# A change to a kernel

A Trainium2 kernel in Tile. Each change is traced through the code before it is run; then its result is given, and at the end why.

## The inputs

From the reference program:

~~~python
D_MODEL = 1024
BATCH = 1
SEQ = 256
DEPTH = 2
N_A_LAYERS = DEPTH // 2
N_B_LAYERS = DEPTH - N_A_LAYERS
POOL_WINDOWS = (2, 4, 8, 16)
N_POOL_GROUPS = len(POOL_WINDOWS)
POOL_GROUP = D_MODEL // N_POOL_GROUPS
HEAD_DIM = 64
N_HEADS = D_MODEL // HEAD_DIM
MOBA_BLOCK = 256
MOBA_TOPK = 3
Q_BLOCK = 128
NUM_BUCKETS = 32
MAX_DISTANCE = 128
D_FF = -(-8 * D_MODEL // (3 * 256)) * 256
EPS = 1e-6
DEPTH_2 = 1
CTX_LEN = 256
GRID_W = 64
HG_HEADS = 4
HG_DK = 128
HG_DV = 128
HG_KEY_WIDTH = HG_HEADS * HG_DK
HG_WIDTH = HG_HEADS * HG_DV
HG_CHUNK = 16
CM_CHUNK = 128
CM_GROUPS = 4
CM_WIDTH = 512
CM_GROUP_DIM = CM_WIDTH // CM_GROUPS
ROWS_PER_CHUNK = CM_CHUNK // GRID_W
SPLIT_IDX = (HG_KEY_WIDTH, 2 * HG_KEY_WIDTH, 3 * HG_KEY_WIDTH, 3 * HG_KEY_WIDTH + HG_WIDTH,
             3 * HG_KEY_WIDTH + 2 * HG_WIDTH, 3 * HG_KEY_WIDTH + 2 * HG_WIDTH + 2 * CM_WIDTH)
D_IN = 3 * HG_KEY_WIDTH + 2 * HG_WIDTH + 2 * CM_WIDTH + 2 * D_MODEL
N_EXPERTS = 64
TOP_K = 8
def setup_inputs(seed=0):
    out = dict(first_inputs(seed))
    for name, value in second_inputs(seed + 1).items():
        if name != "x":
            out[name + "_2"] = value
    return out
def setup_inputs(seed=0):
    import zlib
    import numpy as np
    out = dict(_drawn_inputs(seed))
    spreads = {}
    factors = {'ctx_2': 4.952,
     'c_ctx_2': 5.013,
     'g_post_ffn_2': 4.032,
     'lb_logits_2': 6.733,
     'g_hgrn_out_2': 2.775,
     'cm_ln_b_2': 5.651}
    for name, (base, spread) in spreads.items():
        noise = np.random.default_rng([zlib.crc32(name.encode()), seed]).standard_normal(out[name].shape)
        drawn = base * np.exp(spread * noise) if base else spread * noise
        out[name] = jnp.asarray(drawn.astype(out[name].dtype))
    for name, factor in factors.items():
        out[name] = (out[name] * factor).astype(out[name].dtype)
    return out
~~~

## The kernel

This version passes the check below. Parts that the changes do not touch are left out, as marked.

~~~python
from contextlib import ExitStack
import numpy as np
import concourse.bass as bass
import concourse.tile as tile
from concourse import mybir
from concourse.bass import ds
F32 = mybir.dt.float32
F32R = mybir.dt.float32r
BF = mybir.dt.bfloat16
I32 = mybir.dt.int32
AF = mybir.ActivationFunctionType
ALU = mybir.AluOpType
AX = mybir.AxisListType
ET = mybir.EngineType
PSUM = bass.MemoryType.PSUM
DRAM = bass.MemoryType.DRAM
D = 1024
T = 256
NF = 22
TAIL = 2
EPS = 1e-6
BIG = 1.0e30
N_EX = 64
CAP = 64
NLIST = 32
NEX = 11
NEX2 = 8
NFIX = 8
UNITS = "FFFFSSMHMSMMHMSMMHMSMMMHSMMM"
ROOM = {"F": (2, 64), "H": (1, 128), "M": (2, 64), "S": (4, 32)}
NUNIT = len(UNITS)
def column_plan():
    count = {k: UNITS.count(k) * ROOM[k][0] for k in "HMS"}
    assert sum(count.values()) == N_EX - NFIX and 2 * UNITS[:NFIX // 2].count("F") == NFIX
    at = {"H": 0, "M": count["H"], "S": count["H"] + count["M"]}
    cols, first = [], []
    for k in UNITS[NFIX // 2:]:
        first.append(len(cols))
        for _ in range(ROOM[k][0]):
            cols.extend((at[k], s) for s in range(0, ROOM[k][1], 64))
            at[k] += 1
    return cols, first, count["H"], count["H"] + count["M"]
COLS, FIRST_COL, RANK_M, RANK_S = column_plan()
NCOL = len(COLS)
CTX_UNITS = [(n, b) for n in ("cff", "cfb", "chi") for b in range(4)]
CTX_0 = 7
CTX_AT = list(range(CTX_0, CTX_0 + 8))
def weight_plan():
    plan = []
    def ffn(l):
        for fb in range(NF):
            plan.extend([("gate", l, fb), ("up", l, fb)])
            if 0 <= fb - 1 < NF - TAIL:
                plan.append(("down", l, fb - 1))
            if l == 1 and fb in CTX_AT:
                plan.append(CTX_UNITS[CTX_AT.index(fb)])
        plan.extend(("down", l, f) for f in range(NF - TAIL, NF))
    ffn(0)
    for n in ("k", "v", "q", "o"):
        plan.extend((n, b) for b in range(8))
    ffn(1)
    plan.extend(CTX_UNITS[len(CTX_AT):])
    for n, k in (("ff", 4), ("fb", 4), ("hq", 4), ("hi", 4), ("cv", 4), ("cu", 4), ("hg", 4), ("ga", 8), ("gb", 8)):
        plan.extend((n, b) for b in range(k))
    for b in range(4):
        plan.extend([("wa", b), ("wb", b)])
    plan.extend(("out", b) for b in range(8))
    return plan
PLAN = weight_plan()
GB_LOADS = (0, 0, 1, 1, 1, 3, 2, 2)
MERGE_LOADS = (2, 3, 3, 3, 4, 4, 4, 5)
OUT_LOADS = (5, 5, 6, 6)
GU_AT = (4, 1, 1, 6)
POOL_FILLS, O_FILLS = ((), ((0, 0),), ((0, 1),)), ((), ((9, 0), (9, 1)), ())
F0_FILLS = (((6, 0), (6, 1)), ((7, 0), (7, 1)), ())
F0_SPLITS = (None, None, 0)
POOL_SPLITS = (0, None, 1)
O_SPLITS = (None, None, 0)
O_TAIL = 2
AH2 = 1
FIRST = (3, 3)
DOWN_AHEAD = (0, 1)
LAST_AHEAD = (0, 2)
HALF_FIRST = (2, 0)
NWARM, PM_ACT = 6, 2
MC_AT, LN_AT = (1, 3)
ADA_AT = ((10, (2, 2, 4)), (8, (12, 13, 15)), (11, (16, 17, 18)))
# ... lines 88 to 94 stand in the diff
        self.nland, self.nsplit, self.ahead, self.dahead = nland, nsplit, ahead, dahead
        self.nd = self.ns = self.nu = 0
        self.landed, self.split, self.lo = {}, {}, None
    def loads(self, upto):
        while self.nd <= min(upto, len(PLAN) - 1):
            t = self.pool.tile([128, 1024], F32, tag="land", bufs=self.nland, name="wland")
            self.K.nc.sync.dma_start(out=t, in_=self.src[self.nd])
            self.landed[self.nd] = t
            self.nd += 1
    def splits(self, upto):
        nc = self.K.nc
        while self.ns <= min(upto, len(PLAN) - 1):
            self.loads(self.ns + self.dahead)
            t = self.landed.pop(self.ns)
            h = self.pool.tile([128, 1024], F32R, tag="hi", bufs=self.nsplit, name="whi")
            l = self.pool.tile([128, 1024], F32R, tag="lo", bufs=self.nsplit, name="wlo")
            nc.scalar.copy(h, t)
            late = self.ns - PLAN.index(("ff", 0))
            eng = self.lo or (nc.vector if late < 0 or LO_PARTS[late] == "v" else nc.gpsimd)
            eng.tensor_tensor(l, t, h, op=ALU.subtract)
            self.split[self.ns] = (h, l)
            self.ns += 1
    def get(self, spec, ahead=None):
        assert PLAN[self.nu] == spec, (PLAN[self.nu], spec)
        self.splits(self.nu + (self.ahead if ahead is None else ahead))
        r = self.split.pop(self.nu)
        self.nu += 1
        return r
class Kern:
    def __init__(self, tc, A, dbg=None):
        self.tc, self.nc, self.A, self.dbg = tc, tc.nc, A, dbg
    def dump(self, name, ap):
        if self.dbg is not None and name in self.dbg:
            self.nc.sync.dma_start(out=self.A["dbg_" + name], in_=ap)
    def psw(self, shape=(128, 512)):
        return self.ps.tile(list(shape), F32, tag="w", bufs=2, name="pw")
    def pst(self, shape=(128, 512)):
        return self.ps.tile(list(shape), F32, tag="t", bufs=2, name="pt")
    def psa(self, shape=(128, 512)):
        return self.ps.tile(list(shape), F32, tag="acc", bufs=4, name="pa")
    def small(self, shape, tag, bufs, dt=F32):
        return self.per.tile(list(shape), dt, tag=tag, bufs=bufs, name=tag)
    def row(self, src, at, n, queue=None):
        t = self.per.tile([128, n], F32, tag="grow", bufs=3, name="row")
        (queue or self.nc.gpsimd).dma_start(out=t, in_=bass.AP(tensor=src.tensor, offset=src.offset + at, ap=[[0, 128], [1, n]]))
        return t
    def hT(self):
        t = self.per.tile([128, 2, 8, 256], F32R, tag="h16", name="hT")
        return t[:, 0], t[:, 1]
    def warm(self, func):
        self.nc.scalar.activation(self.small([128, 1], "warm", 2), self.eps, func)
    def square(self, src, ss):
        junk = self.small([128, 512], "junk", 1, BF)
        self.nc.scalar.activation(junk, src, AF.Square, accum_out=ss)
    def squares(self, src, ss):
        for h in range(2):
            self.square(src[h] if isinstance(src, list) else src[:, 512 * h:512 * h + 512], ss[:, h:h + 1])
    def new_ss(self):
        return [self.small([128, 2], "ss", 8) for _ in range(2)]
    def share(self, ss, n):
        self.nc.vector.tensor_scalar(ss[:, 0:1], ss[:, 0:1], 1.0 / n, EPS, op0=ALU.mult, op1=ALU.add)
    def rstd(self, ss, n, shared=False):
        if not shared:
            self.share(ss, n)
        return self.root(ss[:, 1:2], ss[:, 0:1], n)
    def root(self, v, b, n):
        nc = self.nc
        r = self.small([128, 1], "r", 8)
# ... lines 163 to 170 stand in the diff
            P.tensor_tensor(t, y, y, op=ALU.mult)
            P.tensor_tensor(t, t, v, op=ALU.mult)
            P.tensor_scalar(t, t, -0.5, 1.5, op0=ALU.mult, op1=ALU.add)
            P.tensor_tensor(y, y, t, op=ALU.mult)
    def scaled(self, src, r, g, h, sh=None, eng=None):
        nc = self.nc
        sl = slice(512 * h, 512 * h + 512)
        hx = self.small([128, 512], "hx", 3)
        nc.vector.scalar_tensor_tensor(hx, src[:, sl], r, g[:, sl], op0=ALU.mult, op1=ALU.mult)
        if sh is not None:
            (eng or nc.vector).tensor_tensor(hx, hx, sh[:, sl], op=ALU.add)
        return hx
    def t4(self, hx, c, h, dst):
        self.t4_parts(self.t4_flip(hx), c, h, dst)
    def t4_flip(self, hx, psum=None):
        pt = (psum or self.pst)([128, 4, 128])
        for k in range(4):
            self.nc.tensor.transpose(pt[:, k, :], hx[:, 128 * k:128 * k + 128], self.ident)
        return pt
    def t4_parts(self, pt, c, h, dst):
        hi, lo = dst
        o = (slice(None), slice(4 * h, 4 * h + 4), slice(128 * c, 128 * c + 128))
        self.nc.scalar.copy(hi[o], pt)
        self.nc.vector.tensor_tensor(lo[o], pt, hi[o], op=ALU.subtract)
    def fm(self, out, w, act, nk=8, off=0):
        wh, wl = w
        ah, al = act
        for p, (a, b) in enumerate(((wh, ah), (wl, ah), (wh, al))):
            for k in range(nk):
                o = off + 128 * k
                self.nc.tensor.matmul(out, a[:, o:o + 128], b[:, k, :], start=(p == 0 and k == 0),
                                      stop=(p == 2 and k == nk - 1))
    def tm(self, out, act, k, c, w, lo, n, first, last):
        wh, wl = w
        ah, al = act
        cs = slice(128 * c, 128 * c + 128)
        for p, (a, b) in enumerate(((ah, wh), (ah, wl), (al, wh))):
            self.nc.tensor.matmul(out, a[:, k, cs], b[:, lo:lo + n], start=(first and p == 0), stop=(last and p == 2))
    def rows_product(self, nm, act, n_units, tail=TAIL):
        acc = [[self.psa() for _ in range(2)] for _ in range(2)]
        head, at, ws = n_units - tail, [0], {}
        def step():
            b = at[0]
            if b < head:
                w = self.ws.get((nm, b))
                for c in range(2):
                    for nb in range(2):
                        self.tm(acc[c][nb], act, b, c, w, 512 * nb, 512, b == 0, False)
                at[0] += 1
            return b < head
        def rest(c, nb):
            for b in range(head, n_units):
                if b not in ws:
                    ws[b] = self.ws.get((nm, b), n_units - b)
            for b, w in ws.items():
                self.tm(acc[c][nb], act, b, c, w, 512 * nb, 512, False, b == n_units - 1)
            return acc[c][nb]
        return step, rest
    def boundary(self, rest, res, sums, root, half, hT, fills, ahead=1):
        self.ws.lo = self.nc.gpsimd
        hx, pt, late = {}, {}, []
        def flip(c, h):
            pt[c, h] = self.t4_flip(hx[c, h], self.psa if c else None)
        def parts(c, h):
            self.t4_parts(pt[c, h], c, h, hT)
        for nb in range(2):
            res(0, nb, rest(0, nb))
            sums(0, nb)
        acc = [rest(1, nb) for nb in range(2)]
        res(1, 0, acc[0])
        if ahead > 1:
            self.ws.splits(self.ws.nu + ahead - AH2)
        r = root(0)
        sums(1, 0)
        m = HALF_FIRST[len(fills[1])]
        for h in range(m):
            hx[0, h] = half(0, h, r)
        res(1, 1, acc[1])
        sums(1, 1)
        self.ws.splits(self.ws.nu + ahead)
# ... lines 251 to 267 left out
        self.ws.lo = None
        self.late = [lambda r=r: self.ada_post(*r) for r in late if r is not None]
    def boundary_early(self, rest, res, sums, root, half, hT, fills, splits):
        hx, pt = {}, {}
        def ahead(i):
            if splits[i] is not None:
                self.ws.splits(self.ws.nu + splits[i])
# ... lines 275 to 277 left out
        self.ws.lo = self.nc.gpsimd
# ... lines 279 to 309 left out
        self.ws.lo = None
# ... lines 311 to 332 left out
            self.per = per = ctx.enter_context(tc.tile_pool(name="per", bufs=1))
# ... lines 334 to 347 left out
                wp = ws_ctx.enter_context(tc.tile_pool(name="wp", bufs=1, side="left"))
# ... lines 349 to 379 left out
        at = 32 * (nb % 2)
# ... lines 381 to 413 left out
        at = {0: 1, 1: 0, 2: 4, 3: 5, 4: 6, 5: 7}[kind]
# ... lines 415 to 531 left out
    def ffn(self, l, inside):
# ... lines 533 to 536 left out
        for fb in range(NF):
# ... lines 538 to 540 left out
            if fb == NF - 1:
                self.ws.splits(self.ws.nu + LAST_AHEAD[l])
# ... lines 543 to 555 left out
        self.ws.lo = self.nc.gpsimd
        ws = [self.ws.get(("down", l, f), NF - f + DOWN_AHEAD[l]) for f in range(NF - TAIL, NF)]
# ... lines 558 to 600 left out
        slots = [0, 1, 3, 4, 7, 10, 13, 14, 16, 17, 18, 19, 20, 21]
# ... lines 602 to 728 left out
        self.ws.lo = nc.gpsimd
# ... lines 730 to 750 left out
    def second_ffn(self, p):
# ... lines 752 to 759 left out
        vv = [p.tile([128, 512], F32, tag="cv%d" % c, name="cv") for c in range(2)]
# ... lines 761 to 778 left out
        cs, cv = self.new_ss(), self.small([128, 3, 2], "cv", 1)
        def stats(c):
            self.squares(cx[:, c, :], cs[c])
            nc.vector.tensor_tensor(cv[:, 0, c:c + 1], cs[c][:, 0:1], cs[c][:, 1:2], op=ALU.add)
        def roots():
            nc.vector.tensor_scalar(cv[:, 0], cv[:, 0], 1.0 / 1024, EPS, op0=ALU.mult, op1=ALU.add)
            self.newton_rsqrt(cv[:, 0], cv[:, 1], cv[:, 2])
            cr.update((c, cv[:, 1, c:c + 1]) for c in range(2))
# ... lines 787 to 793 left out
        def unit(i, ahead=None):
            nm, b = CTX_UNITS[i]
# ... lines 796 to 798 left out
            w = self.ws.get((nm, b), ahead)
# ... lines 800 to 812 left out
        for nb, at in ADA_AT:
# ... lines 814 to 865 left out
        def root(c):
            V = nc.vector
            self.share(ss[c], 1024)
            t = self.small([128, 1], "r", 8)
            V.tensor_scalar(t, ss[c][:, 1:2], 1.0 / 1024, ss[c][:, 0:1], op0=ALU.mult, op1=ALU.add)
            V.tensor_scalar(t, t, EPS, None, op0=ALU.mult)
            V.scalar_tensor_tensor(t, sf[c][:, 0:1], 1.0 / 1024, t, op0=ALU.mult, op1=ALU.add)
# ... lines 873 to 877 left out
        self.boundary(rest, res, sums, root, lambda c, h, r: self.scaled(x[:, c, :], r, G1, h, sh1), self.hin, (
            [lambda: unit(first, 1), lambda: unit(first + 1, 0)],
            [lambda: unit(first + 2, 1)],
            [lambda: unit(first + 3, 0), lambda: self.ws.splits(self.ws.nu + 1)], [states]), 3)
# ... lines 882 to 884 left out
        self.dump("Sctx", self.S)
    def tile8(self, shape, dt=F32):
        return self.ep.tile(list(shape), dt, tag="ex", bufs=NEX, name="ex")
    def tile_ex(self):
        n = self.nex % (NEX + NEX2)
        self.nex += 1
        if n >= NEX:
            return self.ep2.tile([128, 2048], F32, tag="ex2", bufs=NEX2, name="ex2")
        return self.tile8([128, 2048])
    def mixer(self):
        nc, A = self.nc, self.A
        hT = self.hin
        mc = self.tile8([128, 2048])
        cs = mc[:, 0:1280].rearrange("p (a b) -> p a b", a=10)
        wst = mc[:, 1280:1792].rearrange("p (a b) -> p a b", a=4)
        gout = mc[:, 1792:1920]
        lb = self.tile8([128, 2, 2, 512])
        self.load_lb(lb)
        ln, bst = self.small([128, 1024], "grow", 3), self.small([128, 512], "grow", 3)
        lng, lnb = ln[:, 0:512], ln[:, 512:1024]
        def constants(nm, b):
            if b == MC_AT:
                nc.sync.dma_start(out=mc[:, 0:1920], in_=A["mcst"])
            if b == LN_AT:
                for t, src in ((lng, A["cm_ln_g"]), (lnb, A["cm_ln_b"]), (bst, A["bspat"])):
                    nc.sync.dma_start(out=t, in_=bass.AP(tensor=src.tensor, offset=src.offset, ap=[[0, 128], [1, 512]]))
        post_row = lambda i: self.row(self.rows, 1024 * i, 1024)
        def tmproj(nm, each=lambda nm, b: None):
            zs = [self.psa() for _ in range(2)]
            for b in range(4):
                w = self.ws.get((nm, b))
                for c in range(2):
                    for j in range(2):
                        self.tm(zs[c], hT, 2 * b + j, c, w, 512 * j, 512, b == 0 and j == 0, b == 3 and j == 1)
                each(nm, b)
            return zs
        kf = {}
        kft = [self.tile8([128, 2, 2, 512]) for _ in range(2)]
        def logs(d):
            for c in range(2):
                nc.scalar.activation(kf[d, c][1], kf[d, c][1], AF.Ln)
        for d, nm in enumerate(("ff", "fb")):
            zs = tmproj(nm, constants if d == 0 else lambda nm, b: None)
            self.later()
            for c in range(2):
                kf[d, c] = self.gates(zs[c], lb, d, kft[d][:, c])
            if d == 1:
                logs(0)
                logs(1)
        self.dump("kf", kf[0, 0][0])
        self.dump("lff", kf[0, 0][1])
        qv = self.tile8([128, 2, 1024])
        qT, vt = qv[:, 0].rearrange("p (h t) -> p h t", h=4), qv[:, 1].rearrange("p (c n) -> p c n", c=2)
        sgg = self.tile8([128, 2, 512])
        for b in range(4):
            ps = self.psa([128, 256])
            self.fm(ps, self.ws.get(("hq", b)), hT)
            self.silu2(qT[:, b, :], ps)
        vu = self.tile8([128, 2, 1024])
        vln, uT = vu[:, 0].rearrange("p (c n) -> p c n", c=2), vu[:, 1].rearrange("p (h t) -> p h t", h=4)
        def branches():
            po = yield from self.hgrn(kf, qT, vt, cs)
            bmT = self.tile8([128, 2, 4, 256], F32R)
            for c in range(2):
                ps = self.pst([128, 4, 128])
                for g in range(4):
                    nc.tensor.matmul(ps[:, g, :], vln[:, c, 128 * g:128 * g + 128], wst[:, g, :], start=True, stop=True)
                sl = slice(128 * c, 128 * c + 128)
                b32 = self.scratch().rearrange("p (g t) -> p g t", g=4)
                nc.vector.tensor_tensor(b32, ps, bst.rearrange("p (g t) -> p g t", g=4), op=ALU.add)
                nc.vector.scalar_tensor_tensor(b32, uT[:, :, sl], 0.25, b32, op0=ALU.mult, op1=ALU.mult)
                nc.scalar.copy(bmT[:, 0, :, sl], b32)
                nc.gpsimd.tensor_tensor(bmT[:, 1, :, sl], b32, bmT[:, 0, :, sl], op=ALU.subtract)
                yield
            aT = self.tile8([128, 2, 4, 256], F32R)
            aT = (aT[:, 0], aT[:, 1])
            sq = self.tile8([128, 2, 4, 128])
            v8 = self.small([128, 3, 8], "v8", 1)
            for c in range(2):
                o = po[c].rearrange("p (h d) -> p h d", h=4)
# ... lines 965 to 971 stand in the diff
            a = sq.rearrange("p c h d -> p c (h d)")
            for c in range(2):
                o = po[c].rearrange("p (h d) -> p h d", h=4)
                nc.vector.tensor_tensor(sq[:, c], o, v8[:, 1, 4 * c:4 * c + 4, None].to_broadcast([128, 4, 128]),
                                        op=ALU.mult)
                nc.vector.tensor_tensor(a[:, c], a[:, c], sgg[:, c, :], op=ALU.mult)
                yield
                self.t4(a[:, c], c, 0, aT)
            self.dump("a0", a[:, 0])
            return (bmT[:, 0], bmT[:, 1]), aT
        side = branches()
        state = {}
        def step():
            if "done" not in state:
                try:
                    next(side)
# ... lines 988 to 993 stand in the diff
        zs = tmproj("hi", steps)
        for c in range(2):
            nc.scalar.copy(vt[:, c, :], zs[c])
        zv = tmproj("cv", steps)
        st = self.small([128, 2, 6], "bn", 1)
        mv = self.small([128, 2, 2], "mv", 1)
        rr = self.small([128, 2, 2], "rr", 1)
        def gate_values(i):
            if i < 2:
                self.gelu2(zv[i], vln[:, i, :])
                nc.vector.bn_stats(st[:, i, :], vln[:, i, :])
                nc.vector.bn_aggr(mv[:, i, :], st[:, i, :])
            if i == 2:
                nc.vector.tensor_scalar(mv[:, :, 1], mv[:, :, 1], 0.25, EPS, op0=ALU.mult, op1=ALU.add)
                self.newton_rsqrt(mv[:, :, 1], rr[:, 0, :], rr[:, 1, :])
            if i == 3:
                nc.vector.tensor_scalar(rr[:, 0, :], rr[:, 0, :], 0.5, None, op0=ALU.mult)
            if 3 <= i < 5:
# ... lines 1012 to 1027 stand in the diff
            v4 = sgg[:, c, :].rearrange("p (h d) -> p h d", h=4)
            nc.gpsimd.tensor_tensor(v4, v4, gout[:, None, :].to_broadcast([128, 4, 128]), op=ALU.mult)
        sig = {}
        for nm in ("ga", "gb"):
            sig[nm] = self.tile8([128, 8, 256])
            if nm == "gb":
                self.ex, self.nload, self.nex = {}, 0, 4
                self.yg = self.tile8([128, 2, 1024])
                self.wsh = [self.tile8([128, 2048]) for _ in range(3)]
            for b in range(8):
# ... lines 1038 to 1046 stand in the diff
            step()
        bmT, aT = state["done"]
        self.post_rows = GP1, sh2, G2
        self.yT = yT = self.hT()
        for b in range(8):
            self.loads(MERGE_LOADS[b])
            if b % 2 == 0:
                wa, wb = self.ws.get(("wa", b // 2)), self.ws.get(("wb", b // 2))
            off = 512 * (b % 2)
            ps = self.psa() if b in (1, 3, 5) else self.psw()
            self.fm(ps[:, 256:512], wb, bmT, 4, off)
            self.fm(ps[:, 0:256], wa, aT, 4, off)
            yy = self.scratch().rearrange("p (a t) -> p a t", a=2)
            y1, y2 = yy[:, 0], yy[:, 1]
            nc.vector.scalar_tensor_tensor(y2, sig["gb"][:, b, :], 1.0, ps[:, 256:512], op0=ALU.add, op1=ALU.mult)
            nc.vector.scalar_tensor_tensor(y1, sig["ga"][:, b, :], 1.0, ps[:, 0:256], op0=ALU.add, op1=ALU.mult)
            nc.vector.tensor_tensor(y1, y1, y2, op=ALU.add)
            nc.scalar.copy(yT[0][:, b, :], y1)
            nc.gpsimd.tensor_tensor(yT[1][:, b, :], y1, yT[0][:, b, :], op=ALU.subtract)
    def scratch(self):
        return self.small([128, 512], "hx", 3)
    def silu2(self, dst, z):
        self.nc.scalar.activation(dst, z, AF.Tanh, scale=0.5)
        self.nc.vector.scalar_tensor_tensor(dst, dst, 1.0, z, op0=ALU.add, op1=ALU.mult)
    def gelu2(self, z, dst=None):
        nc = self.nc
        t = self.scratch()[:, 0:z.shape[-1]]
        dst = t if dst is None else dst
        nc.scalar.activation(t, z, AF.Square)
        nc.vector.tensor_scalar(t, t, 0.044715, 1.0, op0=ALU.mult, op1=ALU.add)
        nc.vector.tensor_tensor(t, t, z, op=ALU.mult)
        nc.scalar.activation(t, t, AF.Tanh, scale=0.7978845608028654)
        nc.vector.scalar_tensor_tensor(dst, t, 1.0, z, op0=ALU.add, op1=ALU.mult)
        return dst
    def hgrn(self, kf, qT, vt, cs):
        nc = self.nc
        po, first = None, [True, True]
        kq = []
        for _ in range(2):
            t = self.tile8([128, 2, 4, 256])
            nc.gpsimd.memset(t, 0.0)
            kq.append((t[:, 0], t[:, 1]))
        bk = self.tile8([128, 2, 4, 256])
        b, kT = bk[:, 0], bk[:, 1]
        at = self.tile8([128, 2, 4, 256])
        turn = [0]
        flat = lambda t: t.rearrange("p h t -> p (h t)")
        blk = lambda t, L: flat(t).rearrange("p (m l) -> p m l", l=L)
        def pair():
            turn[0] += 1
            return kq[turn[0] % 2]
        for d in range(2):
            u16 = cs[:, d, :]
            masks = [cs[:, 2 + 4 * d + i, :] for i in range(4)]
            src, tgt = (0, 1) if d == 0 else (1, 0)
            for c in range(2):
                sl = slice(128 * c, 128 * c + 128)
                ps = self.pst([128, 4, 128])
                for h in range(4):
                    nc.tensor.matmul(ps[:, h, :], kf[d, c][1][:, 128 * h:128 * h + 128], u16, start=True, stop=True)
                nc.scalar.copy(b[:, :, sl], ps)
                ps = self.pst([128, 4, 128])
# ... lines 1109 to 1114 stand in the diff
                K, Q = pair()
                nc.vector.tensor_tensor(blk(Q, 16), blk(b, 16), blk(b, 16)[:, :, mid:mid + 1].to_broadcast([128, 64, 16]),
                                        op=ALU.subtract)
                nc.scalar.activation(K, Q, AF.Exp, scale=-1.0)
                nc.scalar.activation(Q, Q, AF.Exp)
                nc.vector.tensor_tensor(K, kT, K, op=ALU.mult)
                nc.vector.tensor_tensor(Q, qT, Q, op=ALU.mult)
                return K, Q
            def level(L):
                v = lambda t: flat(t).rearrange("p (m two l) -> p m two l", two=2, l=L)
                M = 512 // L
                lst = L - 1 if d == 0 else 0
                tot = v(b)[:, :, src, lst:lst + 1].to_broadcast([128, M, L])
                K, Q = pair()
                Ks, Qt = v(K)[:, :, src, :], v(Q)[:, :, tgt, :]
                nc.vector.tensor_tensor(Ks, tot, v(b)[:, :, src, :], op=ALU.subtract)
                nc.scalar.activation(Qt, v(b)[:, :, tgt, :], AF.Exp)
                nc.scalar.activation(Ks, Ks, AF.Exp)
                nc.vector.tensor_tensor(v(b)[:, :, tgt, :], v(b)[:, :, tgt, :], tot, op=ALU.add)
                nc.vector.tensor_tensor(Qt, v(qT)[:, :, tgt, :], Qt, op=ALU.mult)
                nc.vector.tensor_tensor(Ks, v(kT)[:, :, src, :], Ks, op=ALU.mult)
                return K, Q
            def prod(KQ, m):
                K, Q = KQ
                for c in range(2):
                    sl = slice(128 * c, 128 * c + 128)
                    ps = self.pst([128, 4, 128])
                    for h in range(4):
                        nc.tensor.matmul(ps[:, h, :], K[:, h, sl], Q[:, h, sl], start=True, stop=True)
                    nc.vector.copy_predicated(at[:, c, :, sl],
                                              m[:, None, :].to_broadcast([128, 4, 128]).bitcast(I32), ps)
            def across(KQ):
                K, Q = KQ
                ps = self.pst([128, 4, 128])
                ss, tt = slice(128 * src, 128 * src + 128), slice(128 * tgt, 128 * tgt + 128)
                for h in range(4):
                    nc.tensor.matmul(ps[:, h, :], K[:, h, ss], Q[:, h, tt], start=True, stop=True)
                nc.scalar.copy(at[:, src, :, tt], ps)
            prev = near()
            yield
            for i, L in enumerate((16, 32, 64, 128)):
                cur = level(L)
                yield
                prod(prev, masks[i])
                prev = cur
            e1 = pair()[1]
            nc.scalar.activation(e1, b, AF.Exp)
            nc.vector.tensor_tensor(e1, qT, e1, op=ALU.mult)
            yield
            across(prev)
            yield
            if po is None:
                po = [self.psa() for _ in range(2)]
            for c in range(2):
                sl = slice(128 * c, 128 * c + 128)
                for h in range(4):
                    hs = slice(128 * h, 128 * h + 128)
                    terms = [(at[:, c, h, sl], vt[:, c, hs]), (e1[:, h, sl], self.S[:, d, h, :])]
                    if c == tgt:
                        terms.append((at[:, src, h, sl], vt[:, src, hs]))
                    for j, (l, r) in enumerate(terms):
                        nc.tensor.matmul(po[c][:, hs], l, r, start=first[c],
                                         stop=(d == 1 and h == 3 and j == len(terms) - 1), skip_group_check=True)
                        first[c] = False
            yield
        return po
    def post(self, ctx, ws_ctx):
        nc, x = self.nc, self.x
        V = nc.vector
        GP1, sh2, G2 = self.post_rows
        ss, sx = self.new_ss(), self.new_ss()
        step, rest = self.rows_product("out", self.yT, 8, 4)
        yg = self.yg
        for n in OUT_LOADS:
            step()
            self.loads(n)
        while step():
            pass
        self.warm(AF.Sqrt)
        self.h2 = h2 = self.per.tile([128, 2, 2, 1024], F32R, tag="h16", name="h2")
# ... lines 1195 to 1204 left out
        self.at = self.small([128, 128], "lower", 1)
# ... lines 1206 to 1208 left out
        def gain(c, nb, acc):
            V.tensor_tensor(yg[:, c, hs[nb]], acc, GP1[:, hs[nb]], op=ALU.mult)
        def resid(c, h, r, eng):
            sl = hs[h]
            V.scalar_tensor_tensor(x[:, c, sl], yg[:, c, sl], r, x[:, c, sl], op0=ALU.mult, op1=ALU.add)
            eng.tensor_tensor(yg[:, c, sl], x[:, c, sl], G2[:, sl], op=ALU.mult)
        def sqx(c, h):
            self.square(x[:, c, hs[h]], sx[c][:, h:h + 1])
        def second(c, h, r):
            sl = hs[h]
            V.scalar_tensor_tensor(yg[:, c, sl], yg[:, c, sl], r, sh2[:, sl], op0=ALU.mult, op1=ALU.add)
# ... lines 1220 to 1229 left out
        def copies(c, *eng):
            for h in range(2):
                o = h2T[:, 4 * h:4 * h + 4, 128 * c:128 * c + 128]
                eng[h](o, pts[c, h])
# ... lines 1234 to 1240 left out
        for h in range(2):
            resid(0, h, r, (nc.gpsimd, V)[h])
# ... lines 1243 to 1269 left out
        copies(1, nc.scalar.copy, V.tensor_copy)
# ... lines 1271 to 1319 left out
        ws = self.small([128, 2, 2, 64], "sc", 1)
        W, slot = ws[:, 0], ws[:, 1]
# ... lines 1322 to 1330 left out
        self.W, self.slot, self.M = W, slot, M
# ... lines 1332 to 1334 left out
    def shared_products(self):
        self.gu = []
        for c in range(2):
            self.gu.append(self.psw())
            for k in range(8):
                self.nc.tensor.matmul(self.gu[c], self.h2T[:, k, 128 * c:128 * c + 128],
                                      self.wsh[k // 4][:, 512 * (k % 4):512 * (k % 4) + 512], start=(k == 0), stop=(k == 7))
                yield
    def shared_expert(self):
# ... lines 1344 to 1351 left out
        yield
# ... lines 1353 to 1364 left out
        yield
    def placement(self):
        nc, M, ei = self.nc, self.M, self.ei
        V = nc.vector
# ... lines 1369 to 1379 left out
        V.scalar_tensor_tensor(keys, pc[:, 0:n], float(N_EX), self.iota[0:64, 0:n], op0=ALU.mult, op1=ALU.subtract)
        V.scalar_tensor_tensor(key, pc[:, n:n + 1], float(N_EX), key0, op0=ALU.mult, op1=ALU.add)
        V.tensor_scalar(keys, keys, key, None, op0=ALU.is_gt)
        V.reduce_sum(rank, keys, axis=AX.X)
        V.tensor_copy(cnt, pc[:, n:n + 1])
        oe, ob = t(NCOL), t(NCOL)
        V.tensor_scalar(oe, ranks, rank, None, op0=ALU.is_equal)
        V.tensor_tensor(ob, oe, bases, op=ALU.mult)
        yield
# ... lines 1389 to 1391 left out
        V.tensor_copy(self.plan, pe)
        room, less = t(1), t(1)
        V.tensor_scalar(room, rank, RANK_M - 0.5, -64.0, op0=ALU.is_lt, op1=ALU.mult)
        V.tensor_scalar(less, rank, RANK_S - 0.5, 32.0, op0=ALU.is_gt, op1=ALU.mult)
        V.tensor_tensor(less, less, given, op=ALU.mult)
        V.scalar_tensor_tensor(room, room, -64.0, less, op0=ALU.add, op1=ALU.add)
        V.tensor_tensor(cnt, cnt, room, op=ALU.add)
        self.val = self.small([64, 8], "val", 1)
        V.tensor_scalar(self.val[:, 0:4], self.iota[0:64, 0:4], float(CAP), cnt, op0=ALU.mult, op1=ALU.is_lt)
        V.tensor_scalar(room, room, 1000.0, None, op0=ALU.add)
        V.tensor_scalar(self.val[:, 4:8], self.iota[0:64, 0:4], -float(CAP), room, op0=ALU.mult, op1=ALU.add)
        yield
        self.slotp = self.small([128, 2, NCOL], "slotp", 1)
        self.Wp = self.small([128, 2, NCOL], "Wp", 1)
        yield from self.columns(oe, ob, 0.0, self.slotp, self.Wp, tmp.tile([64, 2, 128]))
    def columns(self, oe, ob, off, slots, W, tt):
        nc = self.nc
        for src, dst in ((self.slot, slots), (self.W, W)):
# ... lines 1410 to 1413 left out
            yield
# ... lines 1415 to 1423 left out
            yield
    def overflow(self):
# ... lines 1426 to 1430 left out
        yield
# ... lines 1432 to 1439 left out
        yield
# ... lines 1441 to 1456 left out
        yield from self.columns(oe, ob, -1000.0, self.slotx, self.Wx, t("tt", (64, 2, 128)))
    def load_unit(self, n):
# ... lines 1459 to 1464 left out
        yield from self.load_experts(idx, self.ex[n])
    def load_experts(self, idx, ws):
        src = self.A["ex"]
        for i in range(3):
            for e, x in enumerate(idx):
# ... lines 1470 to 1473 left out
                yield 1
# ... lines 1475 to 1477 left out
    def tiles(self):
        for i in range(3):
            self.nc.sync.dma_start(out=self.wsh[i], in_=self.A["exs"][:, 2048 * i:2048 * i + 2048])
            yield 1
        for n in range(NUNIT):
            yield from self.load_unit(n)
# ... lines 1484 to 1490 left out
    def experts(self):
        tc, nc, A, per = self.tc, self.nc, self.A, self.per
# ... lines 1493 to 1524 left out
        def front(ws, xg, j, inside={}):
# ... lines 1526 to 1538 left out
        def back(ws, act, ow, j, scatter=lambda c, nb: None):
# ... lines 1540 to 1590 left out
        def sides():
            yield from self.placement()
            yield from self.overflow()
# ... lines 1594 to 1653 left out
        self.t, self.at = t, 0
# ... lines 1655 to 1664 left out
def _prepare(I):
# ... lines 1666 to 1673 left out
    cols = {"hq": 0, "ff": 512, "fb": 1024, "hi": 1536, "hg": 2048, "cu": 2560, "cv": 3072, "ga": 3584, "gb": 4608}
    sgu, sdn = I["w_shared_gu_2"][0], I["w_shared_down_2"][0]
    def unit(s):
# ... lines 1677 to 1693 left out
        if k in ("ff", "fb", "hi", "cv", "hg"):
            return tmblk(w_in[:, cols[k]:cols[k] + 512], s[1])
        if k in ("hq", "cu"):
            return fmblk(w_in[:, cols[k]:cols[k] + 512], s[1])
        if k in ("ga", "gb"):
# ... lines 1699 to 1751 left out
    same = lambda L: (ar[:, None] // L) == (ar[None, :] // L)
# ... lines 1753 to 1768 left out
    at = np.zeros((128, 128), f32)
# ... lines 1770 to 1785 left out
~~~

## The check

Each version is built for the chip and then run in the instruction-level simulator with its race detector on. The run must end, and the outputs must be finite and agree with the reference within bounds. A version can fail by a data race, a semaphore race, a deadlock, NaN or inf, wrong values, a read of memory that it has not written, or a refusal by the build. The simulator fills memory that was never written with NaN and refuses most reads of bytes that still belong to an earlier tile. Tile gives a tile its slot at its first write; tiles of one tag take their slots in the order in which the code first writes them, while other ready work may be reordered; a deadlock over slots is found when the kernel is built.

## Change 1, to the kernel above

~~~diff
--- before.py
+++ after.py
@@ -88,7 +88,9 @@
 LO_PARTS = "vvvvvvvvvvvvvvvgvgvgvgvgvgvgvgvgvgvgvgvgvgvgvgvgvgvgvvvvvvvv"
 LOG_AT = (15, 16, 17)
 CTX_STEPS = (0, 1, 1, 2, 3, 3, 4, 5, 5, 6)
-STEPS = {'hi': (0, 1, 0, 1), 'cv': (1, 1, 1, 0), 'cu': (1, 0, 1, 1), 'hg': (1, 0, 1, 0), 'ga': (1, 1, 1, 1, 1, 1, 1, 1), 'gb': (1, 1, 1, 1, 1, 1, 1, 1)}
+STEPS = {'hi': (0, 1, 0, 1), 'cv': (1, 1, 1, 0), 'cu': (1, 0, 1, 1), 'hg': (1, 1, 0, 1), 'ga': (0, 1, 1, 1, 1, 1, 1, 1), 'gb': (1, 1, 1, 0, 1, 1, 1, 1)}
+SPLIT_FIRST = (("cu", 3), ("hg", 0), ("hg", 1))
+NORM_AT = {1: 2, 4: 3, 5: 4}
 class Stream:
     def __init__(self, K, src, pool, nland, nsplit, ahead, dahead):
         self.K, self.src, self.pool = K, src, pool
@@ -163,8 +165,8 @@
         nc.scalar.activation(r, v, AF.Sqrt, scale=1.0 / n, bias=b)
         nc.vector.reciprocal(r, r)
         return r
-    def newton_rsqrt(self, v, y, t):
-        V, P = self.nc.vector, self.nc.gpsimd
+    def newton_rsqrt(self, v, y, t, eng=None):
+        V, P = self.nc.vector, eng or self.nc.gpsimd
         V.tensor_scalar(t.bitcast(I32), v.bitcast(I32), 1, None, op0=ALU.logical_shift_right)
         V.tensor_scalar(y.bitcast(I32), t.bitcast(I32), -1, 0x5F3759DF, op0=ALU.mult, op1=ALU.add)
         for _ in range(3):
@@ -965,7 +967,7 @@
                 nc.scalar.activation(sq[:, c], o, AF.Square)
                 nc.vector.reduce_sum(v8[:, 0, 4 * c:4 * c + 4], sq[:, c], axis=AX.X)
             nc.vector.tensor_scalar(v8[:, 0, :], v8[:, 0, :], 1.0 / 128, EPS, op0=ALU.mult, op1=ALU.add)
-            self.newton_rsqrt(v8[:, 0, :], v8[:, 1, :], v8[:, 2, :])
+            self.newton_rsqrt(v8[:, 0, :], v8[:, 1, :], v8[:, 2, :], nc.vector)
             yield
             yield
             nc.vector.tensor_scalar(v8[:, 1, :], v8[:, 1, :], 0.25, None, op0=ALU.mult)
@@ -988,6 +990,8 @@
                 except StopIteration as e:
                     state["done"] = e.value
         def steps(nm, b):
+            if (nm, b) in SPLIT_FIRST:
+                self.ws.splits(self.ws.nu + 2)
             for _ in range(STEPS[nm][b]):
                 step()
         step()
@@ -1012,16 +1016,15 @@
                 c = i - 3
                 v = vln[:, c, :]
                 nc.vector.tensor_scalar(v, v, mv[:, c, 0:1], rr[:, 0, c:c + 1], op0=ALU.subtract, op1=ALU.mult)
-                nc.gpsimd.tensor_tensor(v, v, lng, op=ALU.mult)
-                nc.gpsimd.tensor_tensor(v, v, lnb, op=ALU.add)
+                nc.vector.tensor_tensor(v, v, lng, op=ALU.mult)
+                nc.vector.tensor_tensor(v, v, lnb, op=ALU.add)
         for b in range(4):
             ps = self.psw([128, 256])
             self.fm(ps, self.ws.get(("cu", b)), hT)
             self.gelu2(ps, uT[:, b, :])
-            gate_values(b)
+            if b < 2:
+                gate_values(b)
             steps("cu", b)
-        gate_values(4)
-        GP1, sh2 = post_row(4), post_row(5)
         zs = tmproj("hg", steps)
         for c in range(2):
             self.silu2(sgg[:, c, :], zs[c])
@@ -1038,9 +1041,13 @@
                 ps = self.psw([128, 256])
                 self.fm(ps, self.ws.get((nm, b)), hT)
                 nc.scalar.activation(sig[nm][:, b, :], ps, AF.Tanh, scale=0.5)
+                if nm == "ga" and b in NORM_AT:
+                    gate_values(NORM_AT[b])
                 steps(nm, b)
                 if nm == "gb":
                     if b == 0:
+                        GP1, sh2 = post_row(4), post_row(5)
+                    if b == 2:
                         G2 = post_row(6)
                     self.loads(GB_LOADS[b])
         while "done" not in state:
@@ -1109,6 +1116,8 @@
                 for h in range(4):
                     nc.tensor.transpose(ps[:, h, :], kf[d, c][0][:, 128 * h:128 * h + 128], self.ident)
                 nc.scalar.copy(kT[:, :, sl], ps)
+                if c < d:
+                    yield
             nc.gpsimd.memset(at, 0.0)
             mid = (7, 8)[d]
             def near():
~~~

### Trace

1. The hunks, in order.
- H1: `STEPS` for hg, ga, gb change; new `SPLIT_FIRST`, `NORM_AT`.
- H2: `newton_rsqrt` gains `eng`, default GpSimd.
- H3: the `v8` root runs on VectorE.
- H4: `steps` calls `ws.splits(nu + 2)` at (cu,3), (hg,0), (hg,1); tags "land", "hi", "lo".
- H5: `lng`/`lnb` ops on `vln` move to VectorE; `gate_values` 2, 3, 4 and `post_row(4)`, `post_row(5)` leave the cu loop; tags "rr", "mv", "grow".
- H6: `gate_values(2,3,4)` at ga b=1,4,5; rows 4 and 5 at gb b=0; row 6 at gb b=2.
- H7: one more yield in `hgrn`, for `c < d`.

2. Yields of the generator. Per direction d: one after `near()`, four in the level loop, one after `e1`, one after `across`, one after the `po` matmuls, 8 in all. Before: 16. `c < d` holds only for d=1, c=0, so 17 now. Step k runs the code up to yield k.
- d=0: yields 1 to 8; `po` is allocated and written in step 8.
- d=1: new yield 9, near 10, levels 11 to 14, e1 15, across 16, `po` 17.
- `branches`: `vln` c=0 read in step 18, c=1 in step 19; squares and root in step 20; step 21 empty; `sgg` c=0 in step 22; step 23 flips c=0 and multiplies c=1; step 24 returns.

3. Step counts along the program. One bare `step()` precedes the hi projection: 1. hi adds 2: 3. cv adds 3: 6. cu (1,0,1,1): 7, 7, 8, 9. hg (1,1,0,1): 10, 11, 11, 12. ga (0,1,1,1,1,1,1,1): 12, 13, 14, 15, 16, 17, 18, 19. gb (1,1,1,0,1,1,1,1): 20, 21, 22, 22, 23, 24, then done. Before the change: hg ends at 11, ga ends at 19, and `vln` was read in steps 17 and 18 (ga b=5, b=6).

4. Is `vln` normalised before `branches` reads it? `gate_values(3)` (c=0, and the 0.5 scaling of `rr`) comes at ga b=4, `gate_values(4)` (c=1) at ga b=5, each before `steps`. The reads `matmul(ps[:, g, :], vln[:, c, ...], wst...)` come in step 18 (ga b=6) and step 19 (ga b=7). Both writes precede both reads in program order, and Tile derives the waits from that order. `gate_values(2)` at b=1 follows `bn_aggr` of i=0,1 at cu b=0,1 and precedes i=3. The scaling of `rr` runs once. Without H7 the c=0 read would fall at b=5, still behind both; the margin is one step.

5. Other read-before-write questions.
- `vt` is copied after the hi projection (step 3) and first read in step 8.
- `uT` is complete after cu and read in step 18.
- `sgg` is written after hg and read in step 22.
- `self.S` is written in lines left out, before `mixer`.
- The new yield sits between c=0 and c=1 of the `b`, `kT` writes for d=1. Step 8 holds the last d=0 reads of `at` and `e1`; step 9 overwrites `b`, `kT` c=0 halves, whose d=0 readers (`e1`, levels) came earlier. `near()` reads both halves in step 10, after c=1 is written in the same step.

6. Tag "acc", 4 slots. `zv` takes 2 and is last read by `gelu2` at cu b=0,1; `gate_values` i≥2 never touches `zv`. `po` takes 2 in step 8 (cu b=2), when `zv` is read out: live 2. hg `zs` takes 2: live 4, released by `silu2`. `po` is last read in step 23 (gb b=4), before the merge loop asks `psa()` at b=1. No fifth tile is needed while four are held.

7. Tag "grow", 3 slots. `ln` and `bst` hold two. `ln` is now last read at ga b=5, `bst` in step 19 at ga b=7. Rows 4, 5 are written at gb b=0 and row 6 at gb b=2. The three rows need all three slots; the readers that free `ln` and `bst` are earlier in program order and need no later "grow" tile. `GP1`, `sh2`, `G2` are bound before `self.post_rows = GP1, sh2, G2` and no printed line reads them sooner. The row DMAs issue on the GpSimd queue; the GpSimd work they could block (`lo` splits, `bmT[:, 1]` c=1 subtract) is either earlier in order or not needed by the `bst` readers (`b32 = ps + bst` on VectorE). No cycle forms.

8. Tag "ex", 11 slots. First writes in order: mc, lb, kft×2 (4), qv (5), kq×2, bk, at (9), vu (10), sgg (11, written after hg). `lb` is read by `gates` before the hq loop, so its slot is free for sig ga (12th). kft[0] is last read in step 1. kft[1] is last read in step 10 now (step 9 before), at hg b=0, ahead of sig ga.
- At ga b=0 live: mc, qv, kq×2, bk, at, vu, sgg, sig ga = 9.
- After step 17: kq×2, bk, at, qv free, leaving mc, vu, sgg, sig ga = 4. Step 18 adds bmT: 5.
- gb: sig gb 6, sq in step 20 gives 7, aT in step 23 gives 8; vu and mc were freed in step 19, so 6. Three `wsh` give 9, `yg` later.
- `GB_LOADS` is unchanged and `self.loads` is in lines left out. sq is first written at gb b=0 both before (step 19 was ga b=7, one trip earlier) and now; corrected: before, sq was written at ga b=7, now at gb b=0, still ahead of any load, since `GB_LOADS[0]` is 0. aT's first write was step 22 (gb b=2) and is now step 23 (gb b=4), after loads up to 1. That is at most one tile ahead, within 11. sq's release (step 24, gb b=5) was gb b=3; the count at b=5 stays at or under 11 with three `wsh`.

9. Does `splits(nu + 2)` overrun "hi"/"lo"? At `steps(nm, b)` unit nu−1 has had all its matmuls issued. The call then holds nu, nu+1, nu+2: 3 unconsumed units, plus nu−1 whose readers are already issued. The next `get` takes nu with nu+1.. already split. So `nsplit` ≥ 3 suffices. The constructor call is left out. The printed `self.ws.get((nm, b), n_units - b)` with tail 4 for "out" splits up to 4 ahead and holds 4 units in `ws`, all read by `rest` afterwards, so `nsplit` ≥ 4 in the passing code. The same call pushes `loads(ns + dahead)`; each landed tile is popped and consumed by the split in order, so the number in flight per split is unchanged. `self.lo` is None in these lines after `boundary`, so `LO_PARTS[late]` picks the engine by unit index, as before.

10. Operand legality. `tensor_tensor` and `tensor_scalar` on `v8` slices are fp32 in SBUF, all from partition 0, so both inputs start in one quadrant. `vln`, `lng`, `lnb` are [128,512] fp32 SBUF. VectorE accepts all of them. The VectorE chain in the root is a run of same-engine read-after-write; the Trainium skill's page "VectorE: DVE Perf Modes" says such a read needs a semaphore, and Tile emits those from the tile history outside critical sections. The arithmetic is the same three Newton trips. Other callers pass no `eng` and keep GpSimd.

11. Tags "hx" (3) and "t" (2): the new yield falls after `scalar.copy(kT...)`, so no `pst` tile is held over it. `gate_values` i≥2 takes no scratch. In step 22 no PSUM tile besides `po` is held over the yield.

12. Weighing. No read precedes its write, and no slot count on the printed lines exceeds its pool. The riskiest new access is the `vln` read in step 18 at ga b=6, closed by `gate_values(NORM_AT[b])` at b=4 and b=5. The remaining doubt is a slot deadlock in "ex" or "hi"/"lo" through lines left out. The version is expected to pass.

Verdict before the run: it passes the check (chance of passing: 85 in 100).

### Result

The version passed the check. It also gave the right result on a Trainium2 chip.

## Why change 1 passed

A near version deadlocked:

~~~text
DeadlockException: Deadlock detected!
Tile row_7007 (needed by I-7008, InstDMACopy from kernel.py::141) is waiting for a slot of tag 'grow' of pool 'per' (bufs=3); all of that tag's slots are held by grow_6215, grow_6216, row_7005.
Tile wland_7059 (needed by I-7060, InstDMACopy from kernel.py::103) is waiting for a slot of tag 'land' of pool 'wp' (bufs=5); all of that tag's slots are held by wland_6847, wland_6892, wland_6951, wland_6987, wland_7023.
If the tiles on a line above must be live at the same time, raise bufs= for their tag or give some of them another tag.
  line 1790, in kernel: with tile.TileContext(nc) as tc:
~~~

From that version to this one:

~~~diff
--- before.py
+++ after.py
@@ -1026,5 +1026,4 @@
                 gate_values(b)
             steps("cu", b)
-        GP1, sh2 = post_row(4), post_row(5)
         zs = tmproj("hg", steps)
         for c in range(2):
@@ -1048,4 +1047,6 @@
                 if nm == "gb":
                     if b == 0:
+                        GP1, sh2 = post_row(4), post_row(5)
+                    if b == 2:
                         G2 = post_row(6)
                     self.loads(GB_LOADS[b])
~~~

The weak place was the tag "grow" (`bufs=3`). Tile gives a tile its slot at its first write, in code order, and frees it after its last reader. `ln` and `bst` hold two slots. The change moves the last read of `ln` (`lng`, `lnb` in `gate_values(4)`) to ga b=5; `bst` is last read in step 19, at ga b=7. `GP1, sh2 = post_row(4), post_row(5)` now stands under `nm == "gb"`, `b == 0`, after both, so every awaited slot has its readers already issued.

The near version kept that line after the cu loop. The message names `row_7007` waiting on "grow", held by `grow_6215`, `grow_6216` (likely `ln`, `bst`) and `row_7005` (likely row 4). Row 5's DMA sits on the GpSimd queue. `splits(nu + 2)` at (cu,3) has already split up to (hg,2), so the first units behind that DMA to which `LO_PARTS` gives "g" are (hg,3), (ga,1) and (ga,3). The root in `gate_values(2)` passes no `eng`, so it also stands on GpSimd behind that DMA, and the readers of `ln` need its result. Those splits likely stall, their landed tiles stay held (the "land" line, `bufs=5`), and `gate_values(3)` and `(4)`, placed after those projections, never free `ln`. The wait comes from the message; the rest of the cycle is read from the code.

The original kernel had the rows in the same place, protected by `gate_values(4)` on the line before. The build found this deadlock, so no program reached a chip.

The trace in hindsight. The forecast was right. Step 7 decided it: "the readers that free `ln` and `bst` are earlier in program order", the condition the near version broke. Step 5 holds, and so does step 8's count of 6 after `vu` and `mc` are freed in step 19. Step 8 first says that `sq` is written at gb b=0 "both before" and now; that is false, and the step corrects it to ga b=7 before the change. Step 8 also lists `mc` ahead of `lb`, but `self.load_lb(lb)` is called before the DMA into `mc` at ff b=1; the count does not change. Step 9's "splits up to 4 ahead" is 3 ahead, since `splits` stops at `len(PLAN) - 1` and "out" ends the plan; the 4 held units stand. Step 1 has `gate_values(4)` and the two rows leave the cu loop, but they stood after it. Step 8's load counts rested on left-out lines. The pass settles the "ex" and "hi"/"lo" doubts.

To carry over. When the last reader of a tile is moved later, recount every later first write of the same tag against `bufs`. A DMA waiting for a slot can hold up the work on its queue that the freeing reader needs.
